# A change to a kernel

A Trainium2 kernel in Tile. Each change is traced through the code before it is run; then its result is given, and at the end why.

## The inputs

From the reference program:

~~~python
D_MODEL = 1024
BATCH = 1
SEQ = 2048
DEPTH = 2
N_EVEN = (DEPTH + 1) // 2
N_ODD = DEPTH // 2
DN_ALPHA = (2.0 * DEPTH) ** 0.25
DN_BETA = (8.0 * DEPTH) ** -0.25
RNN_WIDTH = D_MODEL // 2
RNN_HEADS = 8
RNN_HEAD_DIM = RNN_WIDTH // RNN_HEADS
CONV_WIDTH = 4
RG_C = 8.0
MLA_HEADS = 8
MLA_NOPE = 64
MLA_ROPE = 32
MLA_V = 64
MLA_Q_RANK = D_MODEL // 4
MLA_KV_RANK = D_MODEL // 8
MLA_WIDTH = MLA_HEADS * MLA_V
ROPE_THETA = 10000.0
Q_BLOCK = 128
AB_WIDTH = RNN_WIDTH + MLA_WIDTH
AB_IN = RNN_WIDTH + AB_WIDTH + MLA_Q_RANK + MLA_KV_RANK + MLA_ROPE
SSD_INNER = 2 * D_MODEL
SSD_HEAD_DIM = 64
SSD_HEADS = SSD_INNER // SSD_HEAD_DIM
SSD_GROUPS = 4
SSD_STATE = 128
SSD_CHUNK = 128
SSD_CONV_DIM = SSD_INNER + 2 * SSD_GROUPS * SSD_STATE
SSD_IN = SSD_INNER + SSD_CONV_DIM + SSD_HEADS
kernel_name = "hybrid_rglru_mla_ssd_deepnorm"
~~~

The reference program's inputs, by name, type and shape:

~~~text
x: float32 [1, 2048, 1024]
positions: int32 [1, 2048]
ab_w_in: float32 [1, 1024, 1952]
ab_conv_w: float32 [1, 4, 512]
ab_conv_b: float32 [1, 512]
ab_gate_a_w: float32 [1, 8, 64, 64]
ab_gate_a_b: float32 [1, 512]
ab_gate_x_w: float32 [1, 8, 64, 64]
ab_gate_x_b: float32 [1, 512]
ab_lambda: float32 [1, 512]
mla_q_norm: float32 [1, 256]
mla_kv_norm: float32 [1, 128]
mla_w_uq: float32 [1, 256, 768]
mla_w_ukv: float32 [1, 128, 1024]
ab_w_out: float32 [1, 1024, 1024]
ab_ln_g: float32 [1, 1024]
ab_ln_b: float32 [1, 1024]
ssd_w_in: float32 [1, 1024, 5152]
ssd_conv_w: float32 [1, 4, 3072]
ssd_conv_b: float32 [1, 3072]
ssd_dt_bias: float32 [1, 32]
ssd_a_log: float32 [1, 32]
ssd_d: float32 [1, 32]
ssd_norm: float32 [1, 2048]
ssd_w_out: float32 [1, 2048, 1024]
ssd_ln_g: float32 [1, 1024]
ssd_ln_b: float32 [1, 1024]
~~~

## The kernel

This version passes the check below. Parts that the changes do not touch are left out, as marked.

~~~python
import math
from contextlib import ExitStack
import concourse.bass as bass
import concourse.tile as tile
from concourse import mybir
F32 = mybir.dt.float32
F32R = mybir.dt.float32r
I32 = mybir.dt.int32
AF = mybir.ActivationFunctionType
ALU = mybir.AluOpType
AX = mybir.AxisListType
P = 128
SEQ = 2048
DM = 1024
CH = 512
NCH = SEQ // CH
KB = DM // P
NT = SEQ // P
ALPHA = (2.0 * 2) ** 0.25
NEG = -2.0 ** 100
SCALE = 96 ** -0.5
C_ID, C_TRI, C_ONE = 0, 128, 256
C_FREQ, C_PH, C_TURN = 384, 416, 448
# ... lines 24 to 30 stand in the diff
VB = 2
SP, F1, F2 = 4, 6, 3
VISITS = ([(t, (0,)) for t in range(F1 + F2)] + [(t, (1,)) for t in range(F1 + F2)]
          + [(t, (0, 1)) for t in range(F1 + F2, NT)])
XS = (2, 3, 6, 7, 8, 9, 4, 5, 0, 1)
class K:
    def __init__(self, tc, A, out, dbg=None):
        self.tc, self.nc, self.A, self.out, self.dbg = tc, tc.nc, A, out, dbg or {}
        self.defer = []
        self.unit = 0
    def later(self, lag, fn):
        self.defer.append((self.unit + lag, fn))
    def tick(self):
        self.unit += 1
        while True:
            due = [d for d in self.defer if d[0] <= self.unit]
            if not due:
                return
            d = due[0]
            self.defer.remove(d)
            d[1]()
    def flush(self):
        while self.defer:
            self.tick()
    def flush_of(self, *names):
        while True:
# ... lines 57 to 61 left out
    def load_at(self, at, slot, src, lag=3, eng=None, rows=None):
        nc, box = self.nc, []
        eng = eng or (nc.vector, nc.gpsimd)
        def read():
            st = self.stp.tile([P, 1024], F32, tag="st", name="st")
            nc.sync.dma_start(out=st, in_=src)
            box.append(st)
        def split():
            dst = self.W[:, slot] if isinstance(slot, int) else slot
            hi, lo = dst[:, 0:1024], dst[:, 1024:2048]
            if rows is not None:
                for k in range(2):
                    h, w = slice(512 * k, 512 * k + 512), rows[:, k:k + 1]
                    nc.scalar.activation(out=hi[:, h], in_=box[0][:, h], func=AF.Copy, scale=w)
                    nc.vector.scalar_tensor_tensor(out=lo[:, h], in0=box[0][:, h], scalar=w, in1=hi[:, h].bitcast(F32),
                                                   op0=ALU.mult, op1=ALU.subtract)
                return
            if eng[0] is nc.vector:
                nc.scalar.copy(hi, box[0])
            else:
                nc.gpsimd.tensor_scalar(out=hi, in0=box[0], scalar1=1.0, scalar2=0.0, op0=ALU.mult, op1=ALU.add)
            for k in range(2):
                h = slice(512 * k, 512 * k + 512)
                self.lo(eng[k], lo[:, h], box[0][:, h], hi[:, h])
        self.later(at + lag, split)
        if at:
            self.later(at, read)
# ... lines 89 to 91 left out
        return self.pp.tile([P, 512], F32, tag="ps", name="ps")
    def lo(self, eng, out, src, hi):
        eng.tensor_tensor(out=out, in0=src, in1=hi.bitcast(F32), op=ALU.subtract)
    def mm3(self, ps, terms):
        n = len(terms)
        for i, ((ah, al), (bh, bl)) in enumerate(terms):
            if i and i % 4 == 0:
                self.tick()
            self.nc.tensor.matmul(ps, ah, bh, start=(i == 0), stop=False)
            self.nc.tensor.matmul(ps, ah, bl, start=False, stop=False)
            self.nc.tensor.matmul(ps, al, bh, start=False, stop=(i == n - 1))
    def load_w(self, slot, src):
        nc = self.nc
        st = self.stp.tile([P, 1024], F32, tag="st", name="st")
        nc.sync.dma_start(out=st, in_=src)
        hi, lo = self.W[:, slot, 0:1024], self.W[:, slot, 1024:2048]
        nc.scalar.copy(hi, st)
        self.lo(nc.gpsimd, lo, st, hi)
    def ktile(self, idx):
        i = idx % self.nring
        t = self.ring[:, i, :] if i < 10 else self.W[:, (i - 10) // 2, (i % 2) * 1024:(i % 2) * 1024 + 1024]
        return t[:, 0:512], t[:, 512:1024]
    def run(self):
        nc, tc, A = self.nc, self.tc, self.A
        with ExitStack() as ctx:
            dp = ctx.enter_context(tc.tile_pool(name="dram", bufs=1, space=bass.MemoryType.DRAM))
            core = ctx.enter_context(tc.tile_pool(name="core", bufs=1))
            ctx.enter_context(tc.manual_schedule())
            self.W = core.tile([P, 10, 2048], F32R, name="W")
            self.core = core
            self.stp = ctx.enter_context(tc.tile_pool(name="stp", bufs=2))
# ... lines 123 to 129 left out
            D = self.D = {}
            D["y0"] = dp.tile([NT, P, KB, P], F32, name="d_y0")
            D["sg"] = dp.tile([4, P, SEQ], F32, name="d_sg")
            D["kr"] = dp.tile([NCH, P, 2, 512], F32R, name="d_kr")
            D["q"] = dp.tile([8, NCH, P, 512], F32, name="d_q")
            D["k"] = dp.tile([4, NCH, P, 2, 512], F32R, name="d_k")
            D["x1"] = dp.tile([SEQ, DM], F32, name="d_x1")
            D["x1T"] = dp.tile([NCH, P, KB, 2, 512], F32R, name="d_x1T")
            D["li"] = dp.tile([len(GROUPS), 512], F32, name="d_li")
            D["cs"] = dp.tile([NT, 32, P], F32, name="d_cs")
            D["tab"] = dp.tile([NCH, 4, P, 4, 5, 8], F32, name="d_tab")
            D["y1"] = dp.tile([NT, P, 16, P], F32, name="d_y1")
            self.pp = ctx.enter_context(tc.tile_pool(name="ps", bufs=8, space=bass.MemoryType.PSUM))
# ... lines 143 to 163 left out
    def xdma(self, c, kp):
        if kp in (0, 2) or self.xall:
            st = self.xsp.tile([P, 2, 512], F32, tag="xs", name="xs", bufs=1 + self.xall)
        else:
            st = self.stp.tile([P, 2, 512], F32, tag="st", name="st")
        self.nc.sync.dma_start(out=st, in_=self.A["xT"][c % NCH, :, 2 * kp:2 * kp + 2, :])
        return st
    def xsplit(self, c, kp, st):
        nc = self.nc
        for j in range(2):
            hi, lo = self.xk(c, 2 * kp + j)
            (nc.vector.tensor_copy if j and kp == 3 else nc.scalar.copy)(hi, st[:, j])
            self.lo(nc.vector if j else nc.gpsimd, lo, st[:, j], hi)
    def xk(self, c, kb):
        return self.ktile(self.xbase + c * KB + kb)
    def wblk(self, slot, kb):
        w = self.W[:, slot, :]
        return w[:, kb * 128:kb * 128 + 128], w[:, 1024 + kb * 128:1024 + kb * 128 + 128]
    def layer0(self):
        nc, tc, A = self.nc, self.tc, self.A
# ... lines 184 to 205 left out
        with ExitStack() as c2:
            self.at = c2.enter_context(tc.tile_pool(name="at", bufs=1))
            self.prp = lambda: c2.enter_context(tc.tile_pool(name="pr", bufs=2))
            self.phase_attn()
            self.flush()
    def chunk_units(self, c, units, more, done=0):
        nxt = {}
        for u, fn in enumerate(units):
# ... lines 214 to 219 left out
            fn()
# ... lines 221 to 223 left out
    def phase_a1(self):
        nc, A, p, v = self.nc, self.A, self.a1, self.nc.vector
        wab = p.tile([P, 4, 2, 2, 128], F32R, name="wab")
        gst = [p.tile([P, 2, 512], F32, tag="aa", name="aa", bufs=2)[:, 0] for _ in range(2)]
        for st in gst:
            nc.gpsimd.memset(st, 0.0)
        ws = self.stp.tile([P, 1024], F32, tag="st", name="st")
        xs = [p.tile([P, 2, 512], F32, tag=k, name=k, bufs=2) for k in ("xc", "r", "ig", "hh")]
        for kp in range(4):
            if kp < 2:
                nc.sync.dma_start(out=ws[:, 512 * kp:512 * kp + 512], in_=A["wA"][0][:, 512 * kp:512 * kp + 512])
            nc.sync.dma_start(out=xs[kp], in_=A["xT"][0, :, 2 * kp:2 * kp + 2, :])
        for kp in range(4):
            if kp < 2:
                hi, lo = (self.W[:, 2, 1024 * i + 512 * kp:1024 * i + 512 * kp + 512] for i in range(2))
                nc.scalar.copy(hi, ws[:, 512 * kp:512 * kp + 512])
                self.lo(v, lo, ws[:, 512 * kp:512 * kp + 512], hi)
            self.xsplit(0, kp, xs[kp])
        self.load_w(3, A["wA"][1])
# ... lines 243 to 264 left out
        def load_gates():
            for n, nm in enumerate(("rga", "rgx")):
                st = gst[n].rearrange("p (k n) -> p k n", k=4)
                nc.scalar.copy(wab[:, :, n, 0, :], st)
                self.lo(v, wab[:, :, n, 1, :], st, wab[:, :, n, 0, :])
        self.later(GT, load_gates)
        def mask():
            nc.scalar.copy(self.im[:, 0], self.ident)
            nc.scalar.copy(self.im[:, 1], ns)
# ... lines 274 to 278 left out
        def pair(c, q):
# ... lines 280 to 283 left out
            def conv(j, ps):
# ... lines 285 to 289 left out
                nc.scalar.activation(out=o, in_=ps, func=AF.Identity, scale=w(3), bias=v0[:, V_CB + b:V_CB + b + 1])
                for k in range(3):
                    d = 3 - k
                    for dst, src in ((o[:, d:], ps[:, :512 - d]), (o[:, :d], halo[:, b, k:])):
                        v.scalar_tensor_tensor(out=dst, in0=src, scalar=w(k), in1=dst, op0=ALU.mult, op1=ALU.add)
                v.tensor_copy(halo[:, b], ps[:, 509:512])
                def split():
                    hl = p.tile([P, 2, 512], F32R, tag="hl", name="hl", bufs=2)
                    nc.scalar.copy(hl[:, 0], o)
                    self.lo(v, hl[:, 1], o, hl[:, 0])
                    self.later(GL, lambda: gates(j, hl))
                self.later(2, split)
            def gates(j, hl):
                b = 2 * q + j
                for n, (k, vb) in enumerate((("r", V_BA), ("ig", V_BX))):
                    ps = self.psum()
                    self.mm3(ps, [((wab[:, b, n, 0], wab[:, b, n, 1]), (hl[:, 0], hl[:, 1]))])
# ... lines 307 to 312 left out
            def tail1():
                a, r, ig, xc = (T[k] for k in ("aa", "r", "ig", "xc"))
                for j in range(2):
                    b = 2 * q + j
                    nc.scalar.activation(out=a[:, j], in_=r[:, j], func=AF.Exp, scale=ca[:, b:b + 1])
                for j in range(2):
                    b = 2 * q + j
                    nc.scalar.activation(out=r[:, j], in_=r[:, j], func=AF.Tanh, scale=nca[:, b:b + 1])
                for j in range(2):
                    nc.gpsimd.tensor_tensor(out=ig[:, j], in0=ig[:, j], in1=xc[:, j], op=ALU.mult)
            def tail2():
# ... lines 324 to 326 left out
                for j in range(2):
                    v.scalar_tensor_tensor(out=r[:, j], in0=a[:, j], scalar=1.0, in1=r[:, j],
                                           op0=ALU.add, op1=ALU.mult)
                    nc.gpsimd.tensor_tensor(out=ig[:, j], in0=ig[:, j], in1=r[:, j], op=ALU.mult)
            def tail3():
                a, h, ig, sg = (T[k] for k in ("aa", "hh", "ig", "sg"))
                for j in range(2):
                    b = 2 * q + j
                    v.tensor_tensor_scan(out=h[:, j], data0=a[:, j], data1=ig[:, j],
                                         initial=carry[:, b:b + 1], op0=ALU.mult, op1=ALU.add)
# ... lines 337 to 343 left out
            def unit(j, gate):
                u = q * 4 + gate * 2 + j
                if c == 0 and u < 6:
                    nw = (0, 1, 4, 5, 2, 3, 6, 7)[u + 2]
                    self.load_at(0, 2 + nw, A["wA"][nw], 2)
                if c == NCH - 1 and u >= 4:
# ... lines 350 to 360 left out
        for c in range(NCH):
            self.chunk_units(c, pair(c, 0) + pair(c, 1), True)
    def load_wc(self, s, at=1):
        nc = self.nc
        box = []
        def read():
            st = self.stp.tile([P, 2, 416], F32, tag="st", name="st")
            nc.sync.dma_start(out=st, in_=self.A["wC"][:, 2 * s:2 * s + 2, :])
            box.append(st)
        def split():
            w = self.W[:, (4, 5, 8, 9)[s], 0:1664].rearrange("p (h k n) -> p h k n", h=2, k=2)
            nc.scalar.copy(w[:, 0], box[0])
            for k, eng in enumerate((nc.vector, nc.gpsimd)):
                self.lo(eng, w[:, 1, k], box[0][:, k], w[:, 0, k])
        self.later(at + 2, split)
        self.later(at, read)
    def wc(self, kb):
        w = self.W[:, (4, 5, 8, 9)[kb // 2], 0:1664].rearrange("p (h k n) -> p h k n", h=2, k=2)
        return w[:, 0, kb % 2], w[:, 1, kb % 2]
    def a2_gate(self, b, c):
        ps = self.psum()
        self.mm3(ps, [(self.wblk((2, 3, 6, 7)[b], kb), self.xk(c, kb)) for kb in range(KB)])
# ... lines 383 to 387 left out
    def a2_begin(self):
        self.xbase = NCH * KB
# ... lines 390 to 397 left out
        for b in range(4):
            self.a2_first.append(self.a2_gate(b, 0))
            self.tick()
    def phase_a2(self):
        nc, A, p, v0, v = self.nc, self.A, self.a2, self.v0, self.nc.vector
        for b in range(4):
            self.a2_gate_post(b, 0, self.a2_first[b])
        self.cT = [self.ctp.tile([P, 2, 3, 512], F32R, name=f"cT{c}") for c in range(NCH)]
        self.wkv = self.ctp.tile([P, 2, 1024], F32R, name="wkv")
        self.rope = self.ctp.tile([P, NT, 64], F32, name="rope")
        def table():
# ... lines 409 to 415 left out
            v.tensor_tensor(out=k, in0=k, in1=row(C_TURN), op=ALU.add)
            v.tensor_scalar(out=k, in0=k, scalar1=12582912.0, scalar2=None, op0=ALU.add)
            v.tensor_scalar(out=k, in0=k, scalar1=-12582912.0, scalar2=None, op0=ALU.add)
            for cw in (6.28125, 0.0019340515136718750, 1.2556659e-06):
                v.scalar_tensor_tensor(out=ang, in0=k, scalar=-cw, in1=ang, op0=ALU.mult, op1=ALU.add)
            v.tensor_tensor(out=ang, in0=ang, in1=row(C_PH), op=ALU.add)
            v.tensor_scalar(out=ang, in0=ang, scalar1=-3.1415925, scalar2=3.1415925, op0=ALU.max, op1=ALU.min)
            self.later(3, lambda: sines(ang))
        def sines(ang):
# ... lines 425 to 427 left out
            nc.gpsimd.tensor_scalar(out=rope[:, :, 16:32], in0=rope[:, :, 0:16], scalar1=1.0, scalar2=0.0, op0=ALU.mult, op1=ALU.add)
            nc.gpsimd.tensor_scalar(out=rope[:, :, 32:48], in0=rope[:, :, 48:64], scalar1=-1.0, scalar2=0.0, op0=ALU.mult, op1=ALU.add)
# ... lines 430 to 432 left out
        def ctile(c, t):
            ps = self.psum()
            terms = []
            for kb in range(KB):
                hi, lo = self.xk(c, kb)
                terms.append(((hi[:, t * 128:t * 128 + 128], lo[:, t * 128:t * 128 + 128]), self.wc(kb)))
            self.mm3(ps[:, 0:416], terms)
            def post():
# ... lines 441 to 444 left out
                nc.gpsimd.tensor_scalar(out=s[:, 2:3], in0=s[:, 0:1], scalar1=1.0 / 256, scalar2=1e-6, op0=ALU.mult, op1=ALU.add)
                nc.gpsimd.tensor_scalar(out=s[:, 3:4], in0=s[:, 1:2], scalar1=1.0 / 128, scalar2=1e-6, op0=ALU.mult, op1=ALU.add)
                nc.gpsimd.tensor_tensor(out=s[:, 0:2], in0=s[:, 2:4], in1=self.half[:, 0:1].to_broadcast([P, 2]), op=ALU.pow)
                def norm():
                    nc.scalar.activation(out=cn[:, 0:256], in_=ps[:, 0:256], func=AF.Copy, scale=s[:, 0:1])
                    nc.scalar.activation(out=cn[:, 256:384], in_=ps[:, 256:384], func=AF.Copy, scale=s[:, 1:2])
                    nc.scalar.copy(cn[:, 384:416], ps[:, 384:416])
                def turn():
# ... lines 453 to 457 left out
                    v.tensor_tensor(out=cn[:, 384:512].rearrange("p (a b) -> p a b", a=4),
                                    in0=kk[:, 0:1].to_broadcast([P, 4, 32]), in1=kk[:, 1:2].to_broadcast([P, 4, 32]), op=ALU.add)
                self.later(1, norm)
                self.later(3 if c else 5, turn)
                self.later(5 if c else 8, lambda: post2(cn))
            def post2(cn):
# ... lines 464 to 468 left out
                lo = self.cT[c][:, 1, :, t * 128:t * 128 + 128]
                nc.scalar.copy(hi, p3[:, 0:3])
                self.lo(v, lo, p3[:, 0:3], hi)
                kr = self.W[:, 4 + t % 2, 1664:1920].rearrange("p (s n) -> p s n", s=2)
                nc.scalar.copy(kr[:, 0], p3[:, 3])
                self.lo(v, kr[:, 1], p3[:, 3], kr[:, 0])
# ... lines 475 to 477 left out
        for c in range(NCH):
            gs = [lambda b=b: gate(b, c) for b in range(4)] if c else []
            cs = [lambda t=t: ctile(c, t) for t in range(4)]
            self.chunk_units(c, gs + cs if c else [lambda: None] + cs, c + 1 < NCH, 0 if c else DONE)
            if c == 1:
                self.load_scaled(self.wkv[:, 0], self.wkv[:, 1], A["wkv"], v0[:, V_KN:V_KN + 1], 4)
    def load_scaled(self, dst_hi, dst_lo, src, g, lag):
        nc = self.nc
        st = self.stp.tile([P, 1024], F32, tag="st", name="st")
        nc.sync.dma_start(out=st, in_=src)
        def split():
            nc.gpsimd.tensor_scalar(out=st, in0=st, scalar1=g, scalar2=0.0, op0=ALU.mult, op1=ALU.add)
            nc.scalar.copy(dst_hi, st)
            self.lo(nc.gpsimd, dst_lo, st, dst_hi)
        self.later(lag, split)
# ... lines 493 to 495 left out
    def qkv_begin(self):
        nc, A, v = self.nc, self.A, self.nc.vector
        vv = self.W[:, 0:8, :].rearrange("p (a b) (k n) -> p a b k n", b=2, n=128)
        cT = self.cT
        self.cnt = 0
        def vunit(tt):
# ... lines 502 to 506 left out
            def post():
                for b in range(2):
                    hi = vv[:, :, b, tt, 64 * b:64 * b + 64]
                    lo = vv[:, :, b, tt, 64 - 64 * b:128 - 64 * b]
                    nc.scalar.copy(hi, p4[:, :, b])
                    self.lo(v, lo, p4[:, :, b], hi)
            self.later(1, post)
        def kunit(pr, c):
            ps = self.psum()
            self.mm3(ps, [((self.wkv[:, 0, pr * 128:pr * 128 + 128], self.wkv[:, 1, pr * 128:pr * 128 + 128]),
                           (cT[c][:, 0, 2], cT[c][:, 1, 2]))])
            def post():
                hl = self.stage()
                nc.scalar.copy(hl[:, 0], ps)
                self.lo(v, hl[:, 1], ps, hl[:, 0])
                nc.sync.dma_start(out=self.D["k"][pr, c].bitcast(F32), in_=hl.bitcast(F32))
            self.later(1, post)
        for kb in range(2):
            self.load_scaled(self.W[:, 8 + kb, 0:1024], self.W[:, 8 + kb, 1024:2048], A["wq"][:, kb, :],
                             self.v0[:, V_QN + kb:V_QN + kb + 1], 12 + 4 * kb)
        for c in range(NCH):
# ... lines 528 to 534 left out
    def phase_qkv(self):
        nc, p = self.nc, self.a3
        cT, D = self.cT, self.D
        T = {}
        def factors(c):
# ... lines 540 to 543 left out
            for e in range(2):
                nc.scalar.activation(out=t[64 * e:64 * e + 64], in_=pt[0:64], func=AF.Copy, scale=SCALE)
        def qunit(h, c):
            ps = self.psum()
            w = lambda s, kb: self.W[:, 8 + kb, s * 1024 + h * 128:s * 1024 + h * 128 + 128]
            self.mm3(ps, [((w(0, kb), w(1, kb)), (cT[c][:, 0, kb], cT[c][:, 1, kb])) for kb in range(2)])
            def post():
# ... lines 551 to 553 left out
                nc.scalar.activation(out=qf[o], in_=ps[o], func=AF.Copy, scale=SCALE)
# ... lines 555 to 559 left out
        for n, (pr, c, e) in enumerate(GROUPS):
            if n < 8:
                self.attn_kv(n)
            qunit(2 * pr + e, c)
# ... lines 564 to 571 left out
    def load_k(self, pr, kc, e):
        r = slice(64 * e, 64 * e + 64)
        self.nc.sync.dma_start(out=self.ring[r, 4 * e + kc, :].bitcast(F32),
                               in_=self.D["k"][pr, kc, r].bitcast(F32).rearrange("p s n -> p (s n)"))
    def attn_kv(self, i):
        kc, e = divmod(i, 2)
        r = slice(64 - 64 * e, 128 - 64 * e)
        self.nc.sync.dma_start(out=self.ring[r, 4 * e + kc, :].bitcast(F32),
                               in_=self.D["kr"][kc, r].bitcast(F32).rearrange("p s n -> p (s n)"))
        self.load_k(0, kc, e)
    def load_q(self, n):
        pr, c, e = GROUPS[n]
        self.qst[n] = self.stp.tile([P, 512], F32, tag="st", name="st")
        self.nc.sync.dma_start(out=self.qst[n], in_=self.D["q"][2 * pr + e, c])
    def split_q(self, n):
        nc, st, t = self.nc, self.qst.pop(n), self.ring[:, 8 + n % 2, :]
        nc.gpsimd.tensor_scalar(out=t[:, 0:512], in0=st, scalar1=1.0, scalar2=0.0, op0=ALU.mult, op1=ALU.add)
        self.lo(nc.gpsimd, t[:, 512:1024], st, t[:, 0:512])
    def phase_attn(self):
        nc, A, p, v = self.nc, self.A, self.at, self.nc.vector
        vv = self.W[:, 0:8, :].rearrange("p h (k n) -> p h k n", n=128)
        ring, D = self.ring, self.D
        N = len(GROUPS)
        im = self.im
        ptx = p.tile([P, 2, 1024], F32R, name="ptx")
        g, li, y = (p.tile([P, 512], F32, name=k) for k in ("g", "li", "y"))
        half = lambda e: slice(64 * e, 64 * e + 64)
        mx = [p.tile([P, 12], F32, name=f"mx{i}") for i in range(6)]
        sms = [p.tile([P, 8], F32, name=f"ls{i}") for i in range(4)]
        prp = self.prp()
        prob, sums, accs = {}, {}, {}
        ready, flow = [], []
        def scores(n, i):
# ... lines 605 to 611 stand in the diff
            ls = sums[n]
            def bank(kc):
                nw = 512 if kc < c else 128 * (i + 1)
                ps = self.psum()
                k = ring[:, 4 * e + kc, :]
                nc.tensor.matmul(ps[:, 0:nw], qh, k[:, 0:nw], start=True, stop=False)
                nc.tensor.matmul(ps[:, 0:nw], qh, k[:, 512:512 + nw], start=False, stop=False)
                nc.tensor.matmul(ps[:, 0:nw], ql, k[:, 0:nw], start=False, stop=kc < c)
# ... lines 620 to 631 stand in the diff
                        trans()
                    prob[n] = prp.tile([P, 7424], F32, tag="pr", name="pr")
                ps, nw = banks[b]
# ... lines 635 to 641 stand in the diff
            def total():
                if c:
# ... lines 644 to 652 stand in the diff
            i0 = max(0, kb - 4 * c)
            ps = self.psum()
            for i in range(i0, 4):
                o = 512 * c * i + 64 * i * (i + 1) + kb * 128
                nc.tensor.transpose(ps[:, i * 128:i * 128 + 128], prob[n][:, o:o + 128], self.ident)
            self.cnt += 1
            k = self.cnt % 6
            hl = self.W[:, 8 + k // 2, k % 2 * 1024:k % 2 * 1024 + 1024] if k < 4 else ptx[:, k - 4]
            hl = hl.rearrange("p (s n) -> p s n", s=2)
            w = slice(128 * i0, 512)
            self.later(TL, lambda: nc.scalar.copy(hl[:, 0, w], ps[:, w]))
            self.later(TL + 1, lambda: self.lo(v, hl[:, 1, w], ps[:, w], hl[:, 0, w]))
            flow.append((n, kb, hl, w))
            if kb == 4 * c + 3:
                prob[n] = None
            if len(flow) > LAG:
                pv()
            self.tick()
        def pv():
            n, kb, hl, w = flow.pop(0)
            pr, c, e = GROUPS[n]
# ... lines 674 to 679 stand in the diff
            for s in range(2):
                nc.tensor.matmul(acc[:, w], vv[:, 2 * pr + e, kb], hl[:, s, w],
                                 start=(kb == 0 and s == 0), stop=(kb == nkb - 1 and s == 1))
            if kb == nkb - 1:
                r, o = half(e), half(1 - e)
                def copy():
                    nc.scalar.copy(y[r], acc[o])
                    nc.gpsimd.tensor_tensor(out=g[r], in0=g[r], in1=li[r], op=ALU.mult)
                def add():
                    v.tensor_tensor(out=y[r], in0=y[r], in1=acc[r], op=ALU.add)
# ... lines 690 to 700 stand in the diff
            for i, s in enumerate(su):
                s()
                self.tick()
                if i == 1 and n + 1 < N:
                    self.split_q(n + 1)
                if i == 2 and n + 2 < N:
                    self.load_q(n + 2)
# ... lines 708 to 735 stand in the diff
            else:
# ... lines 737 to 744 stand in the diff
            self.tick()
        for hf in range(2):
            self.out0_mm(ps[hf], 0, hf, 4, 8)
            self.tick()
    def out0_load(self, tt):
        self.nc.sync.dma_start(out=self.ring[:, 6 + tt % 4, :].bitcast(F32),
                               in_=self.D["y0"][tt].rearrange("p k n -> p (k n)"))
    def out0_split(self, tt):
        nc, r = self.nc, 2 * (tt % 3)
        src = self.ring[:, 6 + tt % 4, :].bitcast(F32)
        nc.scalar.copy(self.ring[:, r, :], src)
        for k, eng in enumerate((nc.vector, nc.gpsimd)):
            h = slice(512 * k, 512 * k + 512)
            self.lo(eng, self.ring[:, r + 1, h], src[:, h], self.ring[:, r, h])
    def out0_mm(self, ps, tt, half, k0, k1):
        r, n0 = 2 * (tt % 3), half * 512
        for kb in range(k0, k1):
            ah, al = (self.ring[:, r + s, kb * 128:kb * 128 + 128] for s in range(2))
            bh, bl = self.W[:, kb, n0:n0 + 512], self.W[:, kb, 1024 + n0:1536 + n0]
            self.nc.tensor.matmul(ps, ah, bh, start=(kb == 0), stop=False)
            self.nc.tensor.matmul(ps, ah, bl, start=False, stop=False)
            self.nc.tensor.matmul(ps, al, bh, start=False, stop=(kb == KB - 1))
    def phase_out0(self, p):
        nc, A, D = self.nc, self.A, self.D
        gb = p.tile([P, 2, DM], F32, name="gb", bufs=1)
        nc.sync.dma_start(out=gb, in_=A["ln0"].partition_broadcast(P))
        xs = {}
# ... lines 772 to 775 left out
        def unit(tt, half):
# ... lines 777 to 783 left out
            def post():
                x, s = xs[tt]
                self.residual(x, s, ps, half)
                if half:
                    self.later(1, lambda: scale(x, s))
            self.later(2, post)
            def scale(x, s):
                self.layernorm(x, s, gb)
                nc.sync.dma_start(out=D["x1"][tt * P:tt * P + P, :], in_=x)
                self.later(4, lambda: turn(x))
            def turn(x):
                c, t = divmod(tt, 4)
                st = []
                for hf in range(2):
# ... lines 798 to 804 left out
                    nc.scalar.copy(f, p3)
                    nc.scalar.copy(o[:, :, 0], p3)
                    self.lo(nc.gpsimd, o[:, :, 1], f, o[:, :, 0])
                    st.append(o)
# ... lines 809 to 812 left out
        for tt in range(NT):
            if tt + 1 < NT:
                load_x(tt + 1)
            if 0 < tt and tt + 1 < NT:
                self.later(1, lambda tt=tt: self.out0_split(tt + 1))
            if 0 < tt and tt + 3 < NT:
                self.later(2, lambda tt=tt: self.out0_load(tt + 3))
# ... lines 820 to 828 left out
    def dt_setup(self, p):
        nc, A = self.nc, self.A
        self.wdt = p.tile([P, KB, 64], F32R, name="wdt", bufs=1)
        st = self.stp.tile([P, KB, 32], F32, tag="st", name="st")
        nc.sync.dma_start(out=st, in_=A["wdt"])
        nc.scalar.copy(self.wdt[:, :, 0:32], st)
        self.lo(nc.vector, self.wdt[:, :, 32:64], st, self.wdt[:, :, 0:32])
# ... lines 836 to 838 left out
    def dt_tile(self, p, tt, xt):
        nc = self.nc
        c, t = divmod(tt, 4)
        ps = self.psum()
        for kb in range(KB):
# ... lines 844 to 849 left out
        def post():
            nc.scalar.copy(d, ps[0:64, 0:128])
            self.later(2, turn)
        def turn():
            pt = self.psum()
            nc.tensor.transpose(pt[:, 0:64], d, self.ident[0:64, 0:64])
            def add():
                o = dr[:, t]
                nc.vector.tensor_tensor(out=o, in0=pt[:, 0:32], in1=self.dtv[:, 0], op=ALU.add)
                nc.vector.tensor_tensor(out=o, in0=o, in1=pt[:, 32:64], op=ALU.add)
                if t == 3:
                    self.dt_chunk(p, c, dr)
            self.later(1, add)
        self.later(1, post)
    def dt_chunk(self, p, c, dr):
        nc, D = self.nc, self.D
# ... lines 866 to 887 left out
        def turn():
# ... lines 889 to 892 left out
            nc.scalar.copy(ct, pt[0:32])
# ... lines 894 to 898 left out
        self.later(6, turn)
    def wslot(self, s):
        return s if s < 4 else (8, 9, 4, 5, 6, 7)[s - 4]
    def ssd_weights(self):
        A = self.A
        for s, at in ((6, 1), (7, 1), (8, 4), (9, 5), (0, 7), (1, 8), (2, 10), (3, 11)):
            self.load_at(at, self.wslot(s), A["w1"][0, s])
    def xslot(self, n, kb):
        return self.ring[:, XS[(KB * n + kb) % 10], :]
    def load_xk(self, n, *kbs):
        for kb in kbs:
            self.nc.sync.dma_start(out=self.xslot(n, kb).bitcast(F32),
                                   in_=self.D["x1T"][n % NCH, :, kb].bitcast(F32).rearrange("p s n -> p (s n)"))
    def phase_ssd(self, ctx):
        self.nring = 10
        nc, A, pc, D, v = self.nc, self.A, self.l1c, self.D, self.nc.vector
# ... lines 915 to 920 left out
        N = 4 * NCH
        xslot, load_xk = self.xslot, self.load_xk
        zw = lambda kb, s: self.W[:, kb // 2, s * 1024 + (kb % 2) * 512:s * 1024 + (kb % 2) * 512 + 512]
        G, S = {}, {}
        def table(n):
            g, c = divmod(n, NCH)
            t = S[n]["tab"] = p.tile([P, 4, 5, 8], F32, tag="tab", name="tab", bufs=2)
            nc.sync.dma_start(out=t, in_=D["tab"][c, g])
        def conv(g, u, ps, o):
            b = blk(g, 6 + u if u < 4 else u)
            w = lambda k: vec[:, b, k:k + 1]
            nc.scalar.activation(out=o, in_=ps, func=AF.Identity, scale=w(3), bias=w(4))
            def taps():
                for k in range(3):
                    d = 3 - k
                    for dst, src in ((o[:, d:], ps[:, :512 - d]), (o[:, :d], halo[:, u, k:])):
                        v.scalar_tensor_tensor(out=dst, in0=src, scalar=w(k), in1=dst, op0=ALU.mult, op1=ALU.add)
# ... lines 938 to 948 left out
        def post(n, s, ps):
            g, c = divmod(n, NCH)
            st = S[n]
# ... lines 952 to 954 left out
            elif s >= 6:
# ... lines 956 to 961 left out
        def pair(n, ss, mid=None, free=None):
            us = [(s, self.psum(), list(terms(n, s))) for s in ss]
            def block(ps, tm, k):
                (ah, al), (bh, bl) = tm[k]
                nc.tensor.matmul(ps, ah, bh, start=(k == 0), stop=False)
                nc.tensor.matmul(ps, ah, bl, start=False, stop=False)
                nc.tensor.matmul(ps, al, bh, start=False, stop=(k == KB - 1))
# ... lines 969 to 993 left out
        def step(n, j, t0):
            g, c = divmod(n, NCH)
            tt = 4 * c + j
            first, last = tt == 0, tt == NT - 1
            tok = slice(j * 128, j * 128 + 128)
            R = {}
            def prep():
                if j == 0:
                    table(n)
                R["t"] = [S[n]["tab"][:, j, i] for i in range(5)]
                e = p.tile([P, 8, 128], F32, tag="e", name="e", bufs=2)
                nc.sync.dma_start(out=e, in_=D["cs"][tt, 8 * g:8 * g + 8].partition_broadcast(P))
                R["e"] = e
            def expo():
                dt, cs, ecs, dd, cd = R["t"]
                e = R["e"]
                for hd in range(8):
                    nc.scalar.activation(out=e[:, hd], in_=e[:, hd], func=AF.Relu, scale=-1.0, bias=cs[:, hd:hd + 1])
                nc.scalar.activation(out=e, in_=e, func=AF.Exp, scale=-1.0)
            def turn():
                st = S[n]
                px = R["px"] = self.psum()
                for u in range(4):
                    nc.tensor.transpose(px[:, u * 128:u * 128 + 128], st["x", u][:, tok], self.ident)
                pb = R["pb"] = self.psum()
                nc.tensor.transpose(pb[:, 0:128], st["B"][:, tok], self.ident)
                nc.tensor.matmul(pb[:, 128:256], st["B"][:, tok], st["C"][:, tok], start=True, stop=True)
            def spread():
                dt, cs, ecs, dd, cd = R["t"]
                px, pb = R["px"], R["pb"]
                xs = R["xs"] = p.tile([P, 512], F32, tag="xs", name="xs")
                if not last:
                    t1 = R["t1"] = p.tile([P, 512], F32, tag="t1", name="t1")
                    v.tensor_tensor(out=bc(t1), in0=bc(px), in1=hb(dd), op=ALU.mult)
                bh = R["bh"] = p.tile([P, 2, 128], F32R, tag="bh", name="bh")
                nc.scalar.copy(bh[:, 0], pb[:, 0:128])
                cbm = p.tile([P, 128], F32, tag="cbm", name="cbm")
                v.tensor_tensor(out=cbm, in0=pb[:, 128:256], in1=cst[:, C_TRI:C_TRI + 128], op=ALU.mult)
                self.lo(v, bh[:, 1], pb[:, 0:128], bh[:, 0])
                xf = R["xf"] = p.tile([P, 512], F32, tag="xf", name="xf")
                v.tensor_tensor(out=bc(xf), in0=bc(px), in1=hb(dt), op=ALU.mult)
                v.tensor_tensor(out=R["e"], in0=R["e"],
                                in1=cbm.rearrange("p (o n) -> p o n", o=1).to_broadcast([P, 8, 128]), op=ALU.mult)
                if not first:
                    ch = R["ch"] = p.tile([P, 2, 128], F32R, tag="ch", name="ch")
                    nc.scalar.copy(ch[:, 0], S[n]["C"][:, tok])
                    self.lo(nc.gpsimd, ch[:, 1], S[n]["C"][:, tok], ch[:, 0])
                v.tensor_tensor(out=bc(xs), in0=bc(px), in1=hb(dsk[:, 8 * g:8 * g + 8]), op=ALU.mult)
            def split():
                if not last:
                    xd = R["xd"] = p.tile([P, 2, 512], F32R, tag="xd", name="xd")
                    nc.scalar.copy(xd[:, 0], R["t1"])
                    self.lo(v, xd[:, 1], R["t1"], xd[:, 0])
# ... lines 1047 to 1053 stand in the diff
                    for r in (slice(0, 64), slice(64, 128)):
                        nc.tensor.matmul(py[r, o], e[:, r], xf[:, o], start=True, stop=True)
                if not first:
# ... lines 1057 to 1062 stand in the diff
            def state():
                if first:
                    v.tensor_copy(h, R["pst"])
                elif not last:
                    v.tensor_tensor(out=h, in0=h, in1=R["pst"], op=ALU.add)
                y = R["y"] = p.tile([P, 512], F32, tag="y", name="y", bufs=2)
                if first:
                    v.tensor_tensor(out=y, in0=R["xs"], in1=R["py"], op=ALU.add)
                else:
                    v.tensor_tensor(out=bc(y), in0=bc(R["po"]), in1=hb(R["t"][2]), op=ALU.mult)
                    v.tensor_tensor(out=y, in0=y, in1=R["py"], op=ALU.add)
                    nc.gpsimd.tensor_tensor(out=y, in0=y, in1=R["xs"], op=ALU.add)
                if not last:
                    hl = G["hl"] = p.tile([P, 2, 512], F32R, tag="hl", name="hl")
                    nc.scalar.copy(hl[:, 0], h)
                    self.lo(v, hl[:, 1], h, hl[:, 0])
                nc.gpsimd.tensor_tensor(out=y, in0=y, in1=S[n]["z", j], op=ALU.mult)
            def norm():
                y = R["y"]
                q = R["q"] = p.tile([P, 4], F32, tag="q", name="q", bufs=2)
                j2 = R["e"][:, 0:4].rearrange("p k n -> p (k n)")
                nc.scalar.activation(out=j2, in_=y, func=AF.Square, accum_out=q[:, 0:1])
                nc.gpsimd.tensor_scalar(out=q[:, 1:2], in0=q[:, 0:1], scalar1=1.0 / 512, scalar2=1e-6, op0=ALU.mult, op1=ALU.add)
                nc.gpsimd.tensor_tensor(out=q[:, 2:3], in0=q[:, 1:2], in1=self.half[:, 0:1], op=ALU.pow)
            def scale():
                nc.scalar.activation(out=R["y"], in_=R["y"], func=AF.Copy, scale=R["q"][:, 2:3])
            def back():
                y = R["y"]
                pt = R["pt"] = self.psum()
# ... lines 1092 to 1102 stand in the diff
            self.flush_of("phase_out0", "dt_")
            self.o0.close()
            p = ctx.enter_context(self.tc.tile_pool(name="l1", bufs=1))
            dsk = p.tile([P, 32], F32, name="dsk")
            nc.sync.dma_start(out=dsk, in_=A["dsk"].partition_broadcast(P))
            h = p.tile([P, 512], F32, name="h")
        def unit_order(n):
            if n == 0:
                return [4, 5, 6, 7, 8, 9, 0, 1, 2, 3]
            if n == N - 1:
                return [0, 1, 6, 7, 2, 8, 3, 4, 9, 5]
            return [4, 5, 6, 7, 8, 0, 1, 2, 3, 9] if n % NCH == 0 else [4, 5, 0, 6, 1, 7, 2, 8, 3, 9]
        for n in range(N):
            g, c = divmod(n, NCH)
            S[n] = {}
            if n:
                for j in range(4):
                    step(n - 1, j, 5 + 5 * j)
            if c == NCH - 1 and g + 1 < 4:
                for s, at in ((4, 1), (5, 2), (6, 6), (7, 10), (8, 14), (0, 16), (1, 19), (2, 21), (3, 24), (9, 26)):
                    self.load_at(at, self.wslot(s), A["w1"][g + 1, s])
            if n == N - 1:
                self.out1_weights()
            if c == 0:
                self.later(4, lambda: v.memset(halo, 0.0))
            order = unit_order(n)
            for i in range(0, 10, 2):
                more, mid, free = n + 1 < N, None, None
# ... lines 1131 to 1140 left out
        for j in range(4):
            step(N - 1, j, 5 + SP * j)
        self.out1_first()
    def out1_weights(self):
        self.o1w = {}
        self.nw = self.core.tile([P, 16], F32, name="nw")
        self.nc.sync.dma_start(out=self.nw, in_=self.A["nw"])
        for k, (sl, at) in enumerate(((4, 5), (5, 8), (6, 9), (0, 12), (1, 13), (2, 15), (3, 16), (8, 18), (9, 19), (7, 21))):
            self.o1w[k] = self.W[:, sl]
            self.load_at(at, sl, self.A["wo1"][k], rows=self.nw[:, 2 * (k % 8):2 * (k % 8) + 2])
# ... lines 1151 to 1156 left out
    def out1_split(self, i):
        nc = self.nc
        for q in range(2):
            src, (hi, lo) = self.ring[:, q].bitcast(F32), self.out1_slots(i, q)
            nc.scalar.copy(hi, src)
            self.lo(nc.gpsimd if q else nc.vector, lo, src, hi)
    def out1_mm(self, i, half):
        ps = self.psum()
# ... lines 1165 to 1167 left out
        for kb in range(16):
# ... lines 1169 to 1172 left out
            bh, bl = w[:, m0:m0 + 512], w[:, 1024 + m0:1536 + m0]
            self.nc.tensor.matmul(ps, ah, bh, start=(kb == 0), stop=False)
            self.nc.tensor.matmul(ps, ah, bl, start=False, stop=False)
            self.nc.tensor.matmul(ps, al, bh, start=False, stop=(kb == 15))
# ... lines 1177 to 1179 left out
    def out1_left(self, i, pool, tag, bufs):
        nc, tt = self.nc, VISITS[i][0]
# ... lines 1182 to 1184 left out
        ps = self.out1_mm(i, 0)
        def post():
            nc.vector.scalar_tensor_tensor(out=x, in0=x, scalar=ALPHA, in1=ps, op0=ALU.mult, op1=ALU.add)
            nc.sync.dma_start(out=rows, in_=x)
        self.later(2, post)
    def out1_first(self):
        for i in range(F1):
            self.out1_left(i, self.stp, "st", 2)
    def phase_out1(self):
        nc, A, D = self.nc, self.A, self.D
        with ExitStack() as c1:
# ... lines 1196 to 1202 left out
            for k in range(6):
                self.o1w[10 + k] = w2[:, k]
                self.load_at((0, 0, 3, 4, 6, 7)[k], w2[:, k], A["wo1"][10 + k], rows=self.nw[:, 4 + 2 * k:6 + 2 * k])
            gb = p.tile([P, 2, DM], F32, name="gb1", bufs=1)
            nc.sync.dma_start(out=gb, in_=A["ln1"].partition_broadcast(P))
            def post(tt, half, ps, only):
# ... lines 1209 to 1212 left out
                if half:
                    self.later(1, lambda: scale(tt, x, s))
            def scale(tt, x, s):
# ... lines 1216 to 1233 left out
    def residual(self, x, s, ps, half):
# ... lines 1235 to 1237 left out
        nc.vector.scalar_tensor_tensor(out=xh, in0=xh, scalar=ALPHA, in1=ps, op0=ALU.mult, op1=ALU.add)
        self.statistics(x, s, half)
    def statistics(self, x, s, half):
        nc = self.nc
        nc.vector.bn_stats(out=s[:, 6 * half:6 * half + 6], in_=x[:, half * 512:half * 512 + 512])
        if half:
            nc.vector.bn_aggr(out=s[:, 12:14], in_=s[:, 0:12])
            nc.gpsimd.tensor_scalar(out=s[:, 14:15], in0=s[:, 13:14], scalar1=1.0, scalar2=1e-5, op0=ALU.mult, op1=ALU.add)
            nc.gpsimd.tensor_tensor(out=s[:, 15:16], in0=s[:, 14:15], in1=self.half[:, 0:1], op=ALU.pow)
    def layernorm(self, x, s, gb, h=slice(0, DM), eng=None):
# ... lines 1248 to 1250 left out
        if eng:
            eng.tensor_tensor(out=x, in0=x, in1=gb[:, 1, h], op=ALU.add)
            return
        for k, eng in enumerate((nc.vector, nc.gpsimd)):
            h = slice(512 * k, 512 * k + 512)
            eng.tensor_tensor(out=x[:, h], in0=x[:, h], in1=gb[:, 1, h], op=ALU.add)
    def softplus(self, z, src):
# ... lines 1258 to 1262 left out
        nc.vector.tensor_scalar(out=t, in0=e, scalar1=2.0, scalar2=None, op0=ALU.add)
# ... lines 1264 to 1266 left out
        nc.vector.tensor_scalar(out=t, in0=q, scalar1=2.0 / 17, scalar2=2.0 / 15, op0=ALU.mult, op1=ALU.add)
        for n in (13, 11, 9, 7, 5, 3, 1):
            nc.vector.tensor_tensor(out=t, in0=t, in1=q, op=ALU.mult)
            nc.vector.tensor_scalar(out=t, in0=t, scalar1=2.0 / n, scalar2=None, op0=ALU.add)
        nc.vector.tensor_tensor(out=t, in0=t, in1=e, op=ALU.mult)
        nc.vector.scalar_tensor_tensor(out=o, in0=src, scalar=0.0, in1=t, op0=ALU.max, op1=ALU.add)
# ... lines 1273 to 1286 left out
def arrange(inp):
# ... lines 1288 to 1292 left out
    o["xT"] = c(g["x"][0].T.reshape(KB, P, NCH, CH).transpose(2, 1, 0, 3))
# ... lines 1294 to 1310 left out
    o["wo0"] = c(g["ab_w_out"][0].reshape(KB, P, DM))
# ... lines 1312 to 1322 left out
    o["nw"] = c(g["ssd_norm"][0].reshape(16, P).T)
# ... lines 1324 to 1343 left out
~~~

## The check

Each version is built for the chip and then run in the instruction-level simulator with its race detector on. The run must end, and the outputs must be finite and agree with the reference within bounds. A version can fail by a data race, a semaphore race, a deadlock, NaN or inf, wrong values, a read of memory that it has not written, or a refusal by the build. The simulator fills memory that was never written with NaN and refuses most reads of bytes that still belong to an earlier tile. Tile gives a tile its slot at its first write; tiles of one tag take their slots in the order in which the code first writes them, while other ready work may be reordered; a deadlock over slots is found when the kernel is built.

## Change 1, to the kernel above

~~~diff
--- before.py
+++ after.py
@@ -24,7 +24,7 @@
 NCST = 480
 V_CW, V_CB, V_BA, V_BX, V_LAM, V_QN, V_KN = 0, 16, 20, 24, 28, 32, 34
 NV0 = 35
-GROUPS = [(pr, c, e) for pr in range(4) for c in ((0, 1, 2, 3) if pr % 2 else (3, 2, 1, 0)) for e in range(2)]
+GROUPS = [(pr, c, e) for pr in range(4) for c in (3, 2, 1, 0) for e in range(2)]
 EL, TL, LAG, SLACK = 3, 1, 5, 4
 GL, GT, RT = 3, 3, 5
 DONE, AT, ST, LA = 3, 1, 2, 2
@@ -605,7 +605,7 @@
             pr, c, e = GROUPS[n]
             q = ring[:, 8 + n % 2, :]
             qh, ql = q[:, i * 128:i * 128 + 128], q[:, 512 + i * 128:512 + i * 128 + 128]
-            m, banks = mx[(4 * n + i) % 6], []
+            m, banks = mx[(4 * n + i) % 6], {}
             nm = m[:, 4:5] if c else m[:, 0:1]
             if i == 0:
                 sums[n] = sms[n % 4]
@@ -620,12 +620,12 @@
                 if kc == c:
                     nc.tensor.matmul(ps[:, nw - 128:nw], im[:, 0], im[:, 1], start=False, stop=True)
                 v.tensor_reduce(out=m[:, kc:kc + 1], in_=ps[:, 0:nw], axis=AX.X, op=ALU.max, negate=True)
-                banks.append((ps, nw))
-                if kc == c:
+                banks[kc] = ps, nw
+                if kc == 0:
                     if c:
                         v.tensor_reduce(out=nm, in_=m[:, 0:c + 1], axis=AX.X, op=ALU.min)
                     for b in range(c + 1):
-                        self.later(b + EL, lambda b=b: expo(b))
+                        self.later(b + EL, lambda b=b: expo(c - b))
             def expo(b):
                 if n not in prob:
                     while ready and ready[0][0] < n - 1:
@@ -635,7 +635,7 @@
                 o = 512 * c * i + 64 * i * (i + 1) + 512 * b
                 acc = m[:, 6 + b:7 + b] if c else ls[:, i:i + 1]
                 nc.scalar.activation(out=prob[n][:, o:o + nw], in_=ps[:, 0:nw], func=AF.Exp, bias=nm, accum_out=acc)
-                if b == c:
+                if b == 0:
                     if i == 3:
                         ready.extend((n, kb) for kb in range(4 * c + 4))
                     self.later(1, total)
@@ -644,9 +644,9 @@
                     v.tensor_reduce(out=ls[:, i:i + 1], in_=m[:, 6:7 + c], axis=AX.X, op=ALU.add)
                 if i == 3:
                     v.reciprocal(out=ls[:, 4:8], in_=ls[:, 0:4])
-                    nc.sync.dma_start(out=D["li"][n].rearrange("(i p) -> p i", p=P), in_=ls[:, 4:8])
                     sums.pop(n)
-            return [lambda kc=kc: bank(kc) for kc in range(c + 1)]
+                    self.later(1, lambda: nc.sync.dma_start(out=D["li"][n].rearrange("(i p) -> p i", p=P), in_=ls[:, 4:8]))
+            return [lambda kc=kc: bank(kc) for kc in range(c, -1, -1)]
         def trans():
             n, kb = ready.pop(0)
             pr, c, e = GROUPS[n]
@@ -674,6 +674,7 @@
             nkb = 4 * c + 4
             if kb == 0:
                 accs[n] = self.psum()
+            if kb == nkb - 2:
                 nc.sync.dma_start(out=li[half(e)], in_=D["li"][n].partition_broadcast(64))
                 nc.sync.dma_start(out=g[half(e)], in_=D["sg"][pr, half(e), c * 512:c * 512 + 512])
             acc = accs[n]
@@ -690,11 +691,13 @@
                     accs.pop(n)
                 def fin():
                     nc.gpsimd.tensor_tensor(out=y[r], in0=y[r], in1=g[r], op=ALU.mult)
+                def store():
                     nc.sync.dma_start(out=D["y0"][4 * c:4 * c + 4, r, 4 + pr, :].rearrange("t p n -> p t n"),
                                       in_=y[r].rearrange("p (t n) -> p t n", n=P))
                 self.later(1, copy)
                 self.later(2, add)
                 self.later(3, fin)
+                self.later(5, store)
         for n in range(N):
             pr, c, e = GROUPS[n]
             su = [b for i in range(4) for b in scores(n, i)]
@@ -708,28 +711,26 @@
                 for _ in range(-(-len(ready) // (len(su) - i + SLACK))):
                     trans()
             if pr < 3:
-                if pr % 2 == 0:
-                    self.load_k(pr + 1, c, e)
-                elif c == 3:
-                    for kc in range(NCH):
-                        self.load_k(pr + 1, kc, e)
-            k = n - (N - 8)
+                self.load_k(pr + 1, c, e)
+            k = n - (N - 9)
             if 0 <= k < 6:
                 self.load_at(0, k, A["wo0"][k], 7, (nc.gpsimd, nc.gpsimd))
-        k, old = 0, True
+        k, old, ws = 0, True, []
+        def last_w(i):
+            nc.scalar.copy(self.W[:, 6 + i, 0:1024], ws[i])
+            self.lo(v, self.W[:, 6 + i, 1024:2048], ws[i], self.W[:, 6 + i, 0:1024])
+        def read_w():
+            for i in range(2):
+                ws.append(self.stp.tile([P, 1024], F32, tag="st", name="st"))
+                nc.sync.dma_start(out=ws[i], in_=A["wo0"][6 + i])
+        todo = [(0, read_w), (1, lambda: [self.out0_load(tt) for tt in range(4)]),
+                (6, lambda: self.out0_split(0)), (8, lambda: self.out0_split(1))]
         while ready or flow or any(d[1].__qualname__.endswith("expo") for d in self.defer):
-            if k == 2:
-                for tt in range(4):
-                    self.out0_load(tt)
+            while todo and todo[0][0] <= k:
+                todo.pop(0)[1]()
             if old and k > 3 and not any(x[0] < N - 1 for x in ready + flow):
                 old = False
-                self.load_w(6, A["wo0"][6])
-            if k == 8:
-                self.out0_split(0)
-                st = self.stp.tile([P, 1024], F32, tag="st", name="st")
-                nc.sync.dma_start(out=st, in_=A["wo0"][7])
-            if k == 10:
-                self.out0_split(1)
+                self.later(2, lambda: last_w(0))
             k += 1
             if ready:
                 trans()
@@ -737,8 +738,11 @@
                 if flow:
                     pv()
                 self.tick()
-        nc.scalar.copy(self.W[:, 7, 0:1024], st)
-        self.lo(v, self.W[:, 7, 1024:2048], st, self.W[:, 7, 0:1024])
+        for _, fn in todo:
+            fn()
+        if old:
+            last_w(0)
+        last_w(1)
         ps = self.out0_ps = [self.psum(), self.psum()]
         for hf in range(2):
             self.out0_mm(ps[hf], 0, hf, 0, 4)
@@ -1047,7 +1051,7 @@
                     if not first:
                         nc.gpsimd.tensor_tensor(out=bc(h), in0=bc(h), in1=hb(R["t"][4]), op=ALU.mult)
             def products():
-                bh, ch, xd, xf, hl = (R.get(k) for k in ("bh", "ch", "xd", "xf", "hl"))
+                ch, xf = R.get("ch"), R["xf"]
                 py = R["py"] = self.psum()
                 for k in range(8):
                     o, e = slice(k * 64, k * 64 + 64), R["e"][:, k]
@@ -1057,6 +1061,8 @@
                     hl = G["hl"]
                     po = R["po"] = self.psum()
                     self.mm3(po, [((ch[:, 0], ch[:, 1]), (hl[:, 0], hl[:, 1]))])
+            def products2():
+                bh, xd = R["bh"], R.get("xd")
                 if not last:
                     pst = R["pst"] = self.psum()
                     self.mm3(pst, [((bh[:, 0], bh[:, 1]), (xd[:, 0], xd[:, 1]))])
@@ -1092,11 +1098,13 @@
                 for u in range(4):
                     nc.tensor.transpose(pt[:, u * 128:u * 128 + 128], y[:, u * 128:u * 128 + 128], self.ident)
             def store():
-                o = p.tile([P, 512], F32, tag="yo", name="yo", bufs=2)
+                o = R["o"] = p.tile([P, 512], F32, tag="yo", name="yo", bufs=2)
                 nc.scalar.copy(o, R["pt"])
+            def write():
+                o = R["o"]
                 nc.sync.dma_start(out=D["y1"][tt, :, 4 * g:4 * g + 4].rearrange("p k n -> p (k n)"), in_=o)
-            for at, fn in ((-4, prep), (-1, expo), (0, turn), (0, spread), (2, split), (4, products), (4, state),
-                           (6, norm), (8, scale), (10, back), (10, store)):
+            for at, fn in ((-4, prep), (-1, expo), (0, turn), (0, spread), (2, split), (4, products), (5, products2), (5, state),
+                           (6, norm), (8, scale), (10, back), (10, store), (12, write)):
                 self.later(t0 + at, fn)
         def open_l1():
             nonlocal p, h, dsk
~~~

### Trace

1. The diff, hunk by hunk.
 - `GROUPS`: all four `pr` now run c = 3, 2, 1, 0, so the last two groups, n=30 and n=31, are (3,0,0) and (3,0,1).
 - `scores`: `banks` becomes a dict; banks run kc = c down to 0, and `expo(c - b)` runs in that order.
 - `total`: the `D["li"]` store moves one unit later.
 - `pv`: the `li` and `g` loads move from kb 0 to kb = nkb-2; the `y0` store moves from unit 3 to unit 5.
 - Main loop: `load_k(pr + 1, c, e)` after every group with `pr < 3`; the `wo0` loads begin at n = N-9.
 - Tail: `todo`, `read_w` and `last_w` on tag `st`, W slots 6 and 7, ring slots 0 to 3 and 6 to 9.
 - SSD step: `products` is split. `products2` and `state` now run at +5; the `y1` write runs at +12.

2. Score banks. For c=3 the units are kc 3, 2, 1, 0. The mask matmul, whose condition is `kc == c`, closes the first bank. `m[:, 3]` down to `m[:, 0]` are written, and at kc=0 the minimum over `m[:, 0:4]` goes to `nm`. `expo(3)` runs at +3 and `expo(0)` at +6, with `total` at +7. For c=0 one bank is made, `nm = m[:, 0:1]`, and `expo(0)` runs at +3. Every `banks[b]` exists before its `expo`, and banks are freed in the order of allocation. A `mx` tile returns after six rows, so even six one-unit rows follow the `total` at +4. This closes.

3. K ring. Does `load_k` overwrite a block still wanted? After (pr,3,e) slot 4e+3 is dead, because the remaining groups use kc ≤ 2. After (pr,0,e) slot 4e is dead. The next group with this e, (pr+1,3,e), reads kc=0 last, behind the load just issued. The code order is right.

4. `li`, `g`, `y`. The `li` store is traced two units after the last `expo`. Entry kb=2 of a c=0 group leaves `flow` only after further ticking calls, at least five later `trans` calls in the steady state. In the tail, four `trans` ticks for n=31 precede its drain. The read therefore follows the write. `y[r]` is stored at +5; group n+2 on the same half ends at least 8 ticks later. Closed.

5. W slots and `st`. n=23 to 28 load `wo0` slots 0 to 5. Slot 5 held the values of (pr 2, e 1), whose last group is n=23, well before n=28. Slot 6 waits for groups below 31 to leave `ready + flow`. `read_w` takes both `st` slots and no other tile of that tag comes before `last_w(1)`. This closes.

6. `y0` against `out0_load`. The store `D["y0"][4 * c:4 * c + 4, r, 4 + pr, :]` for n=30 and n=31 fills tiles 0 to 3, block 7. `todo` runs `out0_load` for tt 0 to 3 at k=1, and each reads all eight blocks of `D["y0"][tt]`. Under the old order pr=3 ran c ascending, so these tiles were finished early.
 Can n=31 be finished at k=1? Its last `pv` comes only once `ready` is empty, because its four entries are the last to enter `flow` and five are held back. The store comes five ticks after that. At k=1 it has not been traced. Partitions 64 to 127 of block 7 are read before their first write. Tile can only order the later write after this read. `out0_split(0)` and kb=7 of `out0_mm` use those bytes. This is a real fault on any schedule, visible in the simulator.

7. SSD steps spaced by 5. Step j+1 has its `spread` due at t0+5, the same unit as `state` of step j. Step j was appended to `defer` earlier and `tick` takes the first due entry, so `products2` and `state` of j come first. Closed for n up to 14.

8. The last n is different: `step(N - 1, j, 5 + SP * j)` with SP = 4. Step 0 has t0=5, so `products2` and `state` are due at 10. Step 1 has t0=9, so `turn` and `spread` are due at 9. Thus `spread(1)` is traced before `state(0)`. Before the change `state(0)` was also due at 9 and, appended first, preceded it.

9. Which tiles cross? `l1` has `bufs=1`, and `xs` and `bh` give no own count. `spread(1)` writes a new `bh` while `products2(0)` has still to read the old one. It also writes a new `xs` on the vector engine, while `state(0)` still reads the old one in `nc.gpsimd.tensor_tensor(out=y, in0=y, in1=R["xs"], op=ALU.add)`.
 That gpsimd read needs `y`, produced by vector instructions of `state(0)`, which stand behind the new `xs` write. The Trainium skill, on PSUM, says that the VectorE queue is strict FIFO. In code order the vector write waits for the slot, the slot for gpsimd, and gpsimd for vector work behind that write: a cycle. It repeats for j = 1 to 2 and 2 to 3.

10. Could scheduling undo the cycle? The vector part of `state(0)` does not depend on `spread(1)`, so a scheduler free to move it ahead would escape. The kernel enters `tc.manual_schedule()` and places every piece by unit, which points to code order being kept; no printed line settles it.

11. Remaining places. `R["o"]` in `yo` has two buffers and `write` at +12 precedes the store two steps later, at +18 even with SP=4. `R["pst"]` is set before `state`, since `products2` comes first in the list. New operands use the same memories as before.

12. Weighing. Two faults stand. The missing `y0` block is certain in the simulator whatever the order. The one-slot `xs` cycle, if code order holds as the manual schedule suggests, is met earlier, while the kernel is built. The forecast is a deadlock over the `xs` slot; should the build reorder around it, a read of unwritten `y0` bytes follows.

Verdict before the run: it deadlocks (chance of passing: 3 in 100).

### Result

The version deadlocked.

~~~text
DeadlockException: Deadlock detected!
Tile xs_21997 (needed by I-22011, InstTensorTensor from kernel.py::1045) is waiting for a slot of tag 'xs' (without tag= or offset=, a tile's tag is its name) of pool 'l1' (bufs=1); all of that tag's slots are held by xs_21874.
Tile e_22012 (needed by I-22013, InstDMACopy from kernel.py::1009) is waiting for a slot of tag 'e' (without tag= or offset=, a tile's tag is its name) of pool 'l1' (bufs=2); all of that tag's slots are held by e_21735, e_21889.
If the tiles on a line above must be live at the same time, raise bufs= for their tag or give some of them another tag.
  line 1348, in kernel: with _tile.TileContext(nc) as tc:
~~~

## Trying a fix

Steps 8 and 9 found it: xs_21997, needed by I-22011, waits for xs_21874, which `state` still reads at SP = 4; e_22012 queues behind. `state` must precede the next `spread` in step N-1. Step 6's `y0` read needs pr=3 ascending again, which the new `load_k` order allows.

~~~diff
--- before.py
+++ after.py
@@ -25,5 +25,5 @@
 V_CW, V_CB, V_BA, V_BX, V_LAM, V_QN, V_KN = 0, 16, 20, 24, 28, 32, 34
 NV0 = 35
-GROUPS = [(pr, c, e) for pr in range(4) for c in (3, 2, 1, 0) for e in range(2)]
+GROUPS = [(pr, c, e) for pr in range(4) for c in ((0, 1, 2, 3) if pr == 3 else (3, 2, 1, 0)) for e in range(2)]
 EL, TL, LAG, SLACK = 3, 1, 5, 4
 GL, GT, RT = 3, 3, 5
@@ -1104,5 +1104,6 @@
                 o = R["o"]
                 nc.sync.dma_start(out=D["y1"][tt, :, 4 * g:4 * g + 4].rearrange("p k n -> p (k n)"), in_=o)
-            for at, fn in ((-4, prep), (-1, expo), (0, turn), (0, spread), (2, split), (4, products), (5, products2), (5, state),
+            late = SP if n == N - 1 else 5
+            for at, fn in ((-4, prep), (-1, expo), (0, turn), (0, spread), (2, split), (4, products), (late, products2), (late, state),
                            (6, norm), (8, scale), (10, back), (10, store), (12, write)):
                 self.later(t0 + at, fn)
~~~

In the last n, `state` of a step is due with the next `spread` and was appended first, so `xs` is free in code order; other n keep +5. Tiles 0 to 3 of `y0` are now stored by n=25, long before `out0_load`, and the first pr=3 group needs only kc=0, loaded after (2,0,e). The risk is a tail again filled by c=3 groups, and left-out lines at the close of `l1`, where `write` comes two units later. Chance of passing: 82 in 100.

The patched version passed the check.

The run confirms that both hunks together pass; the patched version was not run on a chip, and neither hunk was tested alone. The patch cures the cycle, but gives up the later `products2` and `state` in the last n and the descending order of pr=3. "Step 6's `y0` read needs pr=3 ascending again" is too strict: c = 0 early enough suffices. "stored by n=25" holds only as naming the last group whose results fill these tiles, not as a time: the stores of n=25 are traced after the score units of its own group.

## Why change 1 failed

The rule: a write that waits for a one-slot tile must not stand, on its engine's queue, ahead of work that the tile's last reader needs. It comes from `bufs=1` and from the code's ordering by unit, which `tc.manual_schedule()` keeps on each engine. Before the change `state` stood at +4, so at SP = 4 it tied with the next `spread` and, appended first, was traced first.

The trace in hindsight. Steps 8 and 9 decide this fault and hold, with due 10 against due 9. Step 10 left open whether scheduling could escape; the refusal settles that it did not.

The second fault, step 6, was not run in the failing version, because no program was built. The patched version does not have it: c = 0 for pr 3 stands at n=24 and n=25, ahead of six groups, so the `y0` tiles 0 to 3 come before the tail's `out0_load`. The `bh` crossing of step 9 is gone too, since `products2` is again due with the next `spread` and was appended first.

To carry over. When a deferred reader of a one-slot tile moves to a later unit, compare its due unit with the next step's write at every step spacing used, here 5, and 4 in the last n. If the write comes first, check whether the old reader needs work queued behind it on the writing engine.
